# A change to a kernel

A Trainium2 kernel in Tile. Each change is traced through the code before it is run; then its result is given, and at the end why.

## The inputs

From the reference program:

~~~python
D_MODEL = 2048
BATCH = 1
SEQ = 256
DEPTH = 1
PLE_DIM = 256
D_FF = 5632
RET_HEADS = 8
RET_DK = 128
RET_DV = 256
RET_CHUNK = 128
RET_THETA = 10000.0
ATT_HEADS = 16
ATT_KV_HEADS = 4
ATT_DH = 64
WINDOW = 128
ATT_BLOCK = 128
ROPE_THETA = 500000.0
ROPE_DIMS = ATT_DH // 4
LN_EPS = 1e-5
GN_EPS = 1e-5
RET_QK = RET_HEADS * RET_DK
RET_V = RET_HEADS * RET_DV
ATT_Q = ATT_HEADS * ATT_DH
ATT_KV = ATT_KV_HEADS * ATT_DH
IN_SIZES = (RET_QK, RET_QK, RET_V, RET_V, ATT_Q, ATT_KV, ATT_KV, D_MODEL, D_MODEL)
D_IN = sum(IN_SIZES)
SPLIT_POINTS = tuple(int(v) for v in np.cumsum(IN_SIZES)[:-1])
kernel_name = "hybrid_retention_swa_sink_macaron_deepnorm"
_drawn_inputs = setup_inputs
def setup_inputs(seed: int = 0) -> dict:
    key = jax.random.key(seed)
    ks = jax.random.split(key, 20)
    f32 = jnp.float32
    beta = (8.0 * DEPTH) ** -0.25
    def nrm(k, shape, scale):
        return jax.random.normal(k, shape, f32) * scale
    x = jax.random.normal(ks[0], (BATCH, SEQ, D_MODEL), f32)
    p = jax.random.normal(ks[1], (DEPTH, BATCH, SEQ, PLE_DIM), f32)
    offset = jax.random.randint(ks[2], (BATCH, 1), 0, 4096, dtype=jnp.int32)
    positions = offset + jnp.arange(SEQ, dtype=jnp.int32)[None, :]
    ln_g = 1.0 + nrm(ks[3], (DEPTH, 4, D_MODEL), 0.02)
    ln_b = nrm(ks[4], (DEPTH, 4, D_MODEL), 0.02)
    w_ffn1_gu = nrm(ks[5], (DEPTH, D_MODEL, 2 * D_FF), D_MODEL ** -0.5)
    w_ffn1_down = nrm(ks[6], (DEPTH, D_FF, D_MODEL), beta * D_FF ** -0.5)
    w_in = nrm(ks[7], (DEPTH, D_MODEL, D_IN), D_MODEL ** -0.5)
    ret_gn_g = 1.0 + nrm(ks[8], (DEPTH, RET_V), 0.02)
    att_sinks = nrm(ks[9], (DEPTH, ATT_HEADS), 1.0)
    w_ret_out = nrm(ks[10], (DEPTH, RET_V, D_MODEL), RET_V ** -0.5)
    w_att_out = nrm(ks[11], (DEPTH, ATT_Q, D_MODEL), ATT_Q ** -0.5)
    w_mix_out = nrm(ks[12], (DEPTH, D_MODEL, D_MODEL), beta * D_MODEL ** -0.5)
    w_ffn2_gu = nrm(ks[13], (DEPTH, D_MODEL, 2 * D_FF), D_MODEL ** -0.5)
    w_ffn2_down = nrm(ks[14], (DEPTH, D_FF, D_MODEL), beta * D_FF ** -0.5)
    w_ple_gate = nrm(ks[15], (DEPTH, D_MODEL, D_MODEL), D_MODEL ** -0.5)
    w_ple_proj = nrm(ks[16], (DEPTH, PLE_DIM, D_MODEL), beta * PLE_DIM ** -0.5)
    return {"x": x, "p": p, "positions": positions, "ln_g": ln_g, "ln_b": ln_b,
            "w_ffn1_gu": w_ffn1_gu, "w_ffn1_down": w_ffn1_down, "w_in": w_in,
            "ret_gn_g": ret_gn_g, "att_sinks": att_sinks, "w_ret_out": w_ret_out,
            "w_att_out": w_att_out, "w_mix_out": w_mix_out, "w_ffn2_gu": w_ffn2_gu,
            "w_ffn2_down": w_ffn2_down, "w_ple_gate": w_ple_gate, "w_ple_proj": w_ple_proj}
def setup_inputs(seed=0):
    import zlib
    import numpy as np
    out = dict(_drawn_inputs(seed))
    spreads = {}
    factors = {}
    for name, (base, spread) in spreads.items():
        noise = np.random.default_rng([zlib.crc32(name.encode()), seed]).standard_normal(out[name].shape)
        drawn = base * np.exp(spread * noise) if base else spread * noise
        out[name] = __import__('jax').numpy.asarray(drawn.astype(out[name].dtype))
    for name, factor in factors.items():
        out[name] = (out[name] * factor).astype(out[name].dtype)
    return out
~~~

## The kernel

This version passes the check below. Parts that the changes do not touch are left out, as marked.

~~~python
from contextlib import ExitStack
import concourse.bass as bass
import concourse.tile as tile
from concourse import mybir
from concourse._compat import with_exitstack
from concourse.masks import make_identity
F32 = mybir.dt.float32
F32R = mybir.dt.float32r
I32 = mybir.dt.int32
AF = mybir.ActivationFunctionType
ALU = mybir.AluOpType
PSUM = bass.MemoryType.PSUM
P = 128
S = 256
D = 2048
FF = 5632
HR, DK, DV = 8, 128, 256
HA, HKV, DH = 16, 4, 64
WINDOW = 128
ALPHA = 2.0**0.25
LN_EPS = 1e-5
GN_EPS = 1e-5
KD = D // P
KF = FF // P
HELD_MIX, HELD_END = 6, 8
FRONT = 6
FRONT_PAIRS = 3
HELD_PAIRS = 3
SLOTS = 46
SEVEN = (0, 1, 2)
SEVEN_DOWN = (6, 7, 8, 9)
BIG = 3.0e38
MAGIC = 12582912.0
INV_2PI = 0.15915494309189535
TWO_PI = (6.283203125, -1.7814338207244873e-05, -3.4824552130885422e-09, 2.489120021209601e-13)
@with_exitstack
def layer(ctx: ExitStack, tc: tile.TileContext, io):
    nc = tc.nc
    sync, act, dve, pool, pe = nc.sync, nc.scalar, nc.vector, nc.gpsimd, nc.tensor
    const = ctx.enter_context(tc.tile_pool(name="const", bufs=1))
    big = ctx.enter_context(tc.tile_pool(name="big", bufs=1))
    slots = ctx.enter_context(tc.tile_pool(name="slots", bufs=SLOTS))
    small = ctx.enter_context(tc.tile_pool(name="small", bufs=3))
    dram = ctx.enter_context(tc.tile_pool(name="dram", bufs=1, space=bass.MemoryType.DRAM))
    psum = ctx.enter_context(tc.tile_pool(name="psum", bufs=8, space=PSUM))
    def bank(name):
        return psum.tile([P, 512], F32, tag="ps", name=name)
    def banks(name):
        return [bank(name + str(j)) for j in range(2)]
    def slot(shape, dt, name):
        return slots.tile(shape, dt, tag="slot", name=name)
    def half(name):
        return slot([P, 2, 256], F32, name)
    plan = []
    def chunk_of(key):
        name, at = key[0], key[1:]
        if name.endswith("_gu"):
            j, gu, c = at
            w = io[name][2 * j : 2 * j + 2, gu, c // 2, :, c % 2 * 2 : c % 2 * 2 + 2, :]
            return w.rearrange("g p k n -> p g (k n)")
        if name[-1] == "2":
            j, c = at
            w = io[name[:-1]][j : j + 2, c // 2, :, c % 2 * 2 : c % 2 * 2 + 2, :]
            return w.rearrange("g p k n -> p g (k n)")
        return io[name][at]
    def split(dst_hi, dst_lo, src, lo_engine=None):
        act.copy(dst_hi, src)
        (lo_engine or dve).tensor_tensor(dst_lo, src, dst_hi, ALU.subtract)
    class Chunk:
        def __init__(self, key, pieces=1, queue=None):
            src = chunk_of(key)
            self.key, self.paired = key, key[0].endswith("_gu") or key[0][-1] == "2"
            self.name = "_".join(map(str, key))
            self.raw = slot(list(src.shape), F32, "r" + self.name)
            n = src.shape[2] // pieces
            self.parts = [slice(j * n, j * n + n) for j in range(pieces)]
            for at in self.parts:
                (queue or sync).dma_start(self.raw[:, :, at], src[:, :, at])
        def make_hi(self):
            self.hi, self.lo = (slot(list(self.raw.shape), F32R, w + self.name) for w in "hl")
        def make_part(self, at):
            split(self.hi[:, :, at], self.lo[:, :, at], self.raw[:, :, at])
        def make(self):
            self.make_hi()
            split(self.hi, self.lo, self.raw)
        def of(self, v, kk):
            if self.paired:
                return v.rearrange("p g (k n) -> p g k n", k=2)[:, :, kk, :]
            return v[:, kk, :]
        def columns(self, kk):
            return self.of(self.hi, kk), self.of(self.lo, kk)
    class Single:
        loads, makes, keeps, time = 1, 2, 2, 12
        def __init__(self, key):
            self.key = key
        def load(self, **how):
            self.chunk = Chunk(self.key, **how)
        def make(self):
            self.chunk.make()
    class Seven:
        loads, makes, keeps, time = 3, 6, 7, 18
        def __init__(self, key, other):
            self.key, self.other = key, other
        def load(self):
            self.a = a = Chunk(self.key)
            src = chunk_of(self.other)
            self.u, self.b = (slot([P, 2, 512], F32, w + a.name) for w in "ux")
            def shaped(x):
                return x.rearrange("p (g n) -> p g n", g=2) if a.paired else x
            self.shaped = shaped
            (b11, _), (b12, b22) = (
                [a.of(x, e) for e in range(2)] for x in (chunk_of(self.key), src)
            )
            for e in range(2):
                sync.dma_start(shaped(self.u[:, e]), b12)
            sync.dma_start(shaped(self.b[:, 0]), b22)
            pool.dma_start(shaped(self.u[:, 0]), b11, accum_op=ALU.add)
            pool.dma_start(shaped(self.u[:, 1]), b22, accum_op=ALU.add)
        def make(self):
            a, u, shaped = self.a, self.u, self.shaped
            nm = a.name
            b11, b21 = a.of(a.raw, 0), a.of(a.raw, 1)
            v = slot([P, 2, 512], F32, "v" + nm)
            t3, t2, t4 = (shaped(x) for x in (u[:, 1], v[:, 0], v[:, 1]))
            dve.tensor_tensor(t2, b11, t3, ALU.add)
            dve.tensor_tensor(t4, t2, b21, ALU.add)
            def parted(name, x):
                hi, lo = (slot([P, 2, 512], F32R, w + name + nm) for w in "hl")
                split(hi, lo, x)
                return [(hi[:, e], lo[:, e]) for e in range(2)]
            a.make()
            self.b11, self.b21 = a.columns(0), a.columns(1)
            both = slot([P, 2, 512], F32R, "b" + nm)
            self.b22 = both[:, 0], both[:, 1]
            split(both[:, 0], both[:, 1], self.b[:, 0])
            self.t1, self.t3 = parted("u", u)
            self.t2, self.t4 = parted("v", v)
    loaded, ready = [], []
    room = {"slots": 0, "used": 0, "ahead": 45, "far": 90}
    def fill():
        while True:
            queued = sum(u.time for u in ready)
            left = room["slots"] - room["used"]
            if loaded and queued < room["ahead"] and loaded[0].makes <= left:
                u = loaded.pop(0)
                u.make()
                room["used"] += u.keeps - u.loads
                ready.append(u)
                continue
            first = loaded[0] if loaded else plan[0] if plan else None
            queued += sum(u.time for u in loaded)
            if plan and queued < room["far"] and plan[0].loads + first.makes <= left:
                u = plan.pop(0)
                u.load()
                room["used"] += u.loads
                loaded.append(u)
                continue
            return
    def take(key):
        if not ready:
            fill()
        u = ready.pop(0)
        assert u.key == key, (u.key, key)
        return u
    def done(u):
        room["used"] -= u.keeps
        fill()
    def slots_for_weights(n):
        room["slots"] = n
    side = []
    lazy = []
    idle = lambda: None
    def run_side(n=1):
        for _ in range(n):
            if side:
                side.pop(0)()
        if lazy and next(lazy[0], "end") == "end":
            lazy.pop(0)
    def features_chunk(key, n_k, rhs, ps):
        c, chunks = key[-1], n_k // 4
        u = take(key)
        hi, lo = u.chunk.hi, u.chunk.lo
        def high(kk):
            k = 4 * c + kk
            for f in range(2):
                pe.matmul(
                    ps[f], hi[:, kk, f * P : (f + 1) * P], rhs(k),
                    start=k == 0, stop=k == n_k - 1,
                )
        def low(kk):
            k = 4 * c + kk
            for f in range(2):
                pe.matmul(
                    ps[f][:, :S], lo[:, kk, f * P : (f + 1) * P], rhs(k)[:, :S],
                    start=False, stop=False,
                )
        for kk in range(3):
            high(kk)
        if c < chunks - 1:
            high(3)
            for kk in range(4):
                low(kk)
        else:
            for kk in range(4):
                low(kk)
            high(3)
        done(u)
        run_side()
    def features_out(groups, n_k, rhs, before=None):
        for c in range(n_k // 4):
            if before is not None:
                before(c)
            for key, ps in groups:
                features_chunk(key + (c,), n_k, rhs, ps)
    class Sum:
        def __init__(self, ap, n):
            self.ap, self.n, self.left = ap, n, n
        def add(self, left, right):
            (ah, al), (bh, bl) = left, right
            o = self.ap
            if len(bh.shape) == 3:
                o = o.rearrange("p (g n) -> p g n", g=2)
            first = self.left == self.n
            self.left -= 1
            pe.matmul(o, al, bh, start=first, stop=False)
            pe.matmul(o, ah, bh, start=False, stop=False)
            pe.matmul(o, ah, bl, start=False, stop=self.left == 0)
    def half_of(a, t):
        return tuple(x[:, t * P : (t + 1) * P] for x in a)
    def tokens_chunk(chunk, k0, lhs, sums, ts, kks=(0, 1)):
        for t in ts:
            for kk in kks:
                sums[t].add(half_of(lhs(k0 + kk), t), chunk.columns(kk))
    def tokens_out(key, n_k, lhs, ps, n=512, before=None):
        nk = 1024 // n
        sums = [Sum(ps[t][:, :n], n_k) for t in range(2)]
        for c in range(n_k // nk):
            u = take(key + (c,))
            tokens_chunk(u.chunk, c * nk, lhs, sums, (0, 1), range(nk))
            done(u)
            run_side()
    def block_units(units, keys):
        for kind, p in units:
            if kind == "P":
                plan.extend(Single(keys(n, p)) for n in range(2))
            else:
                plan.append(Seven(keys(0, p), keys(1, p)))
    def block(name, units, keys, lhs, forms, sums, fold, before=None):
        sevens = [p for kind, p in units if kind == "S"]
        if sevens:
            p1, p6, p7, q5 = (Sum(bank(f"{name}s{j}"), len(sevens)) for j in range(4))
        for j, (kind, p) in enumerate(units):
            if before is not None:
                before(j)
            if kind == "P":
                for n in range(2):
                    u = take(keys(n, p))
# ... lines 258 to 278 left out
    def seven_forms(full, hi, lo):
        a11, a21 = (full[:, 0::2, t * P : (t + 1) * P] for t in range(2))
        a12, a22 = (full[:, 1::2, t * P : (t + 1) * P] for t in range(2))
        raw = slot([P, 8, P], F32, "sums")
        f5, f6, f7, f3 = (raw[:, 2 * j : 2 * j + 2, :] for j in range(4))
        dve.tensor_tensor(f5, a21, a22, ALU.subtract)
        dve.tensor_tensor(f7, a11, a21, ALU.subtract)
        dve.tensor_tensor(f6, f5, a11, ALU.subtract)
        dve.tensor_tensor(f3, a12, f6, ALU.add)
        split(hi, lo, raw)
        return lambda e: [(hi[:, 2 * j + e, :], lo[:, 2 * j + e, :]) for j in range(4)]
    def seven_common(p1, p6, p7, q5):
        e, w = slot([P, 2, 512], F32, "eve"), slot([P, 2, 512], F32, "evw")
        act.copy(e[:, 0], p1)
        dve.tensor_tensor(w[:, 0], e[:, 0], p6, ALU.add)
        dve.tensor_tensor(e[:, 1], w[:, 0], p7, ALU.add)
        dve.tensor_tensor(w[:, 0], q5, w[:, 0], ALU.subtract)
        dve.tensor_tensor(w[:, 1], q5, e[:, 1], ALU.subtract)
        return e, w
    def plan_features(keys, n_k):
        for c in range(n_k // 4):
            for key in keys:
                plan.append(Single(key + (c,)))
    def plan_tokens(key, n_k, nk=2):
        for c in range(n_k // nk):
            plan.append(Single(key + (c,)))
    def paired_out(key, n_k, lhs, ps, before=None):
        sums = [Sum(ps[t], n_k) for t in range(2)]
        for c in range(n_k // 2):
            if before is not None and c % 2 == 0:
                before(c // 2)
            u = take(key + (c,))
            tokens_chunk(u.chunk, 2 * c, lhs, sums, (0, 1))
            done(u)
            run_side()
# ... lines 314 to 329 left out
    def rsqrt(dst, var, n, eps):
        v = small.tile([P, 2, n], F32, tag=f"nv{n}", name="nv")
# ... lines 332 to 335 left out
        s = small.tile([P, n], I32, tag=f"ns{n}", name="ns")
        dve.tensor_scalar(s, v[:, 0].bitcast(I32), 1, None, ALU.logical_shift_right)
        y = small.tile([P, n], I32, tag=f"ny{n}", name="ny")
        dve.tensor_scalar(y, s, -1.0, float(0x5F3759DF - 2**31), ALU.mult, ALU.add)
        def square(cur, w, name):
            b = small.tile([P, n], F32, tag=f"nb{n}", name=name)
            if n == 1:
                dve.tensor_scalar(b, cur, cur, w, ALU.mult, ALU.mult)
            else:
                dve.tensor_tensor(b, cur, cur, ALU.mult)
                dve.tensor_tensor(b, b, w, ALU.mult)
            return b
        y0 = y.bitcast(F32)
        h = square(y0, v[:, 0], "nh")
        q = small.tile([P, n], F32, tag=f"nq{n}", name="nq")
        dve.scalar_tensor_tensor(q, h, 10.0 / 3.0, h, ALU.subtract, ALU.mult)
        y1 = small.tile([P, n], F32, tag=f"nc{n}", name="ncur")
        dve.scalar_tensor_tensor(y1, q, 5.0, y0, ALU.add, ALU.mult)
        b = square(y1, v[:, 1], "nb")
        dve.scalar_tensor_tensor(dst, b, 3.0, y1, ALU.subtract, ALU.mult)
    def ln_vectors(i):
        out = []
        for name in ("ln_g", "ln_b"):
            for hf in range(2):
                v = slot([P, 1024], F32, f"{name}{i}_{hf}")
                sync.dma_start(
                    v, io[name][0, i : i + 1, hf * 1024 : (hf + 1) * 1024].broadcast_to([P, 1024])
                )
                out.append(v)
        return out[:2], out[2:]
    def ln_stats(stats, i, t, eps):
        mv = small.tile([P, 2], F32, tag="mv", name=f"mv{i}{t}")
        dve.bn_aggr(mv, stats.rearrange("p a b -> p (a b)"))
        rstd = small.tile([P, 1], F32, tag="rstd", name=f"rstd{i}{t}")
        rsqrt(rstd, mv[:, 1:2], 1, eps)
        return mv, rstd
    def ln_normal(y, t, mv, rstd, g, b, k0, nk):
        x = y[k0 // 4][:, t, k0 % 4 * P : (k0 % 4 + nk) * P]
        at = slice(k0 % 8 * P, (k0 % 8 + nk) * P)
        dve.scalar_tensor_tensor(x, x, mv[:, 0:1], g[k0 // 8][:, at], ALU.subtract, ALU.mult)
        dve.scalar_tensor_tensor(x, x, rstd, b[k0 // 8][:, at], ALU.mult, ALU.add)
    def ln_turn(y, t, i, new, k0, nk, keep=None):
        ps = bank(f"lnps{i}{t}{k0}").rearrange("p (a b) -> p a b", a=4)[:, :nk]
        for j in range(nk):
            k = k0 + j
            pe.transpose(ps[:, j, :], y[k // 4][:, t, k % 4 * P : (k % 4 + 1) * P], ident)
        if keep is not None:
            full = keep[:, k0 % 4 : k0 % 4 + nk, t * P : (t + 1) * P]
            act.copy(full, ps)
            ps = full
        dst = new[:, k0 : k0 + nk, :]
        split(dst[:, :, t * P : (t + 1) * P], dst[:, :, S + t * P : S + (t + 1) * P], ps)
    class Norm:
        def __init__(self, cols, sums, combine, y, stats, i, eps, keepers=(), away=None):
            self.cols, self.sums, self.combine, self.y, self.stats = cols, sums, combine, y, stats
            self.i, self.eps, self.away = i, eps, away
            self.keep = {g: slot([P, 4, S], F32, f"keep{i}{g}") for g in keepers}
            self.mvr = {}
        def columns(self, t, n):
            sl = self.y[self.cols[n]][:, t]
            self.combine(sl, self.sums[t][n].ap)
            dve.bn_stats(self.stats[:, t, self.cols[n], :], sl)
        def normal(self, t):
            self.columns(t, len(self.cols) - 1)
            self.mvr[t] = ln_stats(self.stats[:, t], self.i, t, self.eps)
            for k0 in (0, 2):
                ln_normal(self.y, t, *self.mvr[t], *self.vectors, k0, 2)
        def more(self, t, c):
            ln_normal(self.y, t, *self.mvr[t], *self.vectors, 4 * c, 4)
        def turn(self, t, c):
            args = self.y, t, self.i, self.new
            if c < 3:
                self.more(t, c + 1)
            if c == 0:
                for k0 in (0, 2):
                    ln_turn(*args, k0, 2, self.keep.get(c))
            else:
                ln_turn(*args, 4 * c, 4, self.keep.get(c))
        def run(self, steps, lhs, turns):
            self.vectors = ln_vectors(self.i)
            if self.i < 2:
                raw, pt = slot([P, 2, S], F32, "praw"), slot([P, 2, 512], F32R, "pt")
                sync.dma_start(raw, io["pT"])
                split(pt[:, :, :S], pt[:, :, S:], raw)
                p_parts.append(pt)
            self.new = big.tile([P, KD, 512], F32R, tag="ht", name=f"ht{self.i}")
            per = len(steps) // len(self.cols)
            def of_columns(t, j):
                if (j + 1) % per == 0 and j + 1 < len(steps):
                    self.columns(t, j // per)
            def between(n):
                for c, when in enumerate(turns):
                    if n == when:
                        self.turn(0, c)
            held_out(steps, lhs, self.sums, of_columns, lambda: self.normal(0), between)
            self.normal(1)
        def put_away(self):
            if self.away is not None:
                for c in range(4):
                    sync.dma_start(self.away[c], self.y[c])
        def first(self, steps, lhs, sums, turns):
            def hook(n):
                for c, when in enumerate(turns):
                    if n == when:
                        self.turn(1, c)
            kept = []
            for j, (key, k0, n) in enumerate(steps):
                u = take(key)
                kept.append(u)
                tokens_chunk(u.chunk, k0, lhs, [sums[t][n] for t in range(2)], (0,))
                fill()
                hook(j + 1)
            for j, (key, k0, n) in enumerate(steps):
                tokens_chunk(kept[j].chunk, k0, lhs, [sums[t][n] for t in range(2)], (1,))
                done(kept[j])
                hook(len(steps) + j + 1)
            self.put_away()
    def block_stats(stats, y, col):
        for t in range(2):
            dve.bn_stats(stats[:, t, col, :], y[col][:, t])
    def load_columns(src, col, name):
        v = slot([P, 2, 512], F32, f"{name}{col}")
        sync.dma_start(v, src[col])
        return v
    pp = {}
    p_parts = []
    def put_by(blks):
        pt = p_parts.pop()
        lhs = lambda k: (pt[:, k, :S], pt[:, k, S:])
        done_blks = []
        for blk in blks:
            u = take(("w_pp", blk, 0))
            ps = banks(f"pp{blk}")
            tokens_chunk(u.chunk, 0, lhs, [Sum(b, 2) for b in ps], (0, 1))
            done(u)
            done_blks.append((blk, ps))
        for blk, ps in done_blks:
            v = slot([P, 2, 512], F32, f"pps{blk}")
            for t in range(2):
                act.copy(v[:, t], ps[t])
            pp[blk] = dram.tile([P, 2, 512], F32, name=f"ppd{blk}")
            sync.dma_start(pp[blk], v)
    ident = const.tile([P, P], F32, name="ident")
    make_identity(nc, ident)
    cst = const.tile([P, 6], F32, name="cst")
    newton = cst[:, 4:6]
    mask = const.tile([P, 384], F32, name="mask")
    gn = const.tile([P, KD], F32, name="gn")
    sink = const.tile([P, HA], F32, name="sink")
    trig = []
    ht = big.tile([P, KD, 512], F32R, tag="ht", name="xt")
    def load_constants():
        act.dma_start(cst, io["cst"])
        act.dma_start(mask, io["mask"])
        act.dma_start(gn, io["gn"])
        act.dma_start(sink, io["att_sinks"].broadcast_to([P, HA]))
    x_columns = [
        io["x"][0, :, c * 512 : (c + 1) * 512].rearrange("(t p) n -> p t n", t=2) for c in range(4)
    ]
    rows = {i: [dram.tile([P, 2, 512], F32, name=f"y{i}{c}") for c in range(4)] for i in range(2)}
    def rotary_tables():
        pos_i = slot([P, S], I32, "pos_i")
        act.dma_start(pos_i, io["positions"].broadcast_to([P, S]))
        pos = slot([P, S], F32, "pos")
        yield
        dve.tensor_copy(pos, pos_i)
        table = slot([P, 4, S], F32, "trig")
        trig.extend(table[:, j, :] for j in range(4))
        cos_r, sin_r, cos_a, sin_a = trig
        for inv, sgn, cos, sin, nm in ((0, 2, cos_r, sin_r, "r"), (1, 3, cos_a, sin_a, "a")):
            w = slot([P, 4, S], F32, "rot" + nm)
            ang, n, na, nb = (w[:, j, :] for j in range(4))
            dve.tensor_scalar(ang, pos, cst[:, inv : inv + 1], None, ALU.mult)
            dve.tensor_scalar(n, ang, INV_2PI, MAGIC, ALU.mult, ALU.add)
            dve.tensor_scalar(n, n, MAGIC, None, ALU.subtract)
            dve.tensor_scalar(na, n, 1.0 / 2048.0, MAGIC, ALU.mult, ALU.add)
            dve.tensor_scalar(na, na, MAGIC, 2048.0, ALU.subtract, ALU.mult)
            dve.tensor_tensor(nb, n, na, ALU.subtract)
            yield
            for who, j in ((na, 0), (nb, 0), (na, 1), (nb, 1), (na, 2), (nb, 2), (na, 3)):
                dve.scalar_tensor_tensor(ang, who, -TWO_PI[j], ang, ALU.mult, ALU.add)
                if who is nb:
                    yield
            yield
            dve.tensor_scalar(n, ang, 3.1415925, -3.1415925, ALU.min, ALU.max)
            yield
            act.activation(nb, n, AF.Sin)
            yield
            dve.tensor_scalar(sin, nb, cst[:, sgn : sgn + 1], None, ALU.mult)
            dve.tensor_scalar(na, ang, 1.5707963267948966, None, ALU.add)
            dve.tensor_scalar(n, na, 3.141592653589793, -6.283185307179586, ALU.is_gt, ALU.mult)
            dve.tensor_tensor(na, na, n, ALU.add)
            dve.tensor_scalar(na, na, 3.1415925, -3.1415925, ALU.min, ALU.max)
            yield
            act.activation(cos, na, AF.Sin)
            yield
    def gu_units(j):
        if j == 0:
            return [("P", p) for p in range(KD // 2)]
        plain = [("P", p) for p in range(KD // 2) if p not in SEVEN]
        out = plain[: len(plain) - len(SEVEN)]
        for a, p in zip(SEVEN, plain[len(plain) - len(SEVEN) :]):
            out += [("S", a), p]
        return out
    def gu_keys(name, j):
        return lambda n, p: (name + "_gu", j, n, p)
    def down_units():
        first = []
        for g in range(KF // 4):
            first += [("S" if g in SEVEN_DOWN else "P", 2 * g), ("P", 2 * g + 1)]
        plain = [p for p in range(KF // 2) if p // 2 not in SEVEN_DOWN]
        second = [("P", p) for p in plain[:2]]
        rest = plain[2:]
        for g in SEVEN_DOWN:
            for e in range(2):
                second += [("S", 2 * g + e), ("P", rest.pop(0))]
        return first, second + [("P", p) for p in rest[:-HELD_PAIRS]], rest[-HELD_PAIRS:]
    def down_keys(name, b):
        return lambda n, p: (name + "_down", 2 * b + n, p)
    def plan_ffn(name):
        for j in range(KF // 4):
            block_units(gu_units(j), gu_keys(name, j))
        first, second, held = down_units()
        block_units(first, down_keys(name, 0))
        block_units(second, down_keys(name, 1))
        plan.extend(Single(down_keys(name, 1)(n, p)) for n in range(2) for p in held)
    def ffn(name, i, ht, norm, keep, residual, keepers, away):
        slots_for_weights(6 if i == 0 else 24)
        rhs = lambda k: (ht[:, k, :S], ht[:, k, S:])
        raws = []
        made = {}
        def forms(p):
            return made[p // 2](p % 2)
        def turned(j, v):
            raw = slot([P, 4, S], F32, f"{name}a{j}")
            raws.append(raw)
            ps = banks(f"{name}t{j}")
            for k in range(4):
                for t in range(2):
                    at = slice(k % 2 * S + t * P, k % 2 * S + t * P + P)
                    pe.transpose(ps[k // 2][:, at], v[:, t, k * P : (k + 1) * P], ident)
            for h in range(2):
                act.copy(raw[:, 2 * h : 2 * h + 2], ps[h].rearrange("p (b n) -> p b n", b=2))
        acts = {}
        def convert(g):
            hi, lo = (slot([P, 4, S], F32R, f"{name}a{w}{g}") for w in "hl")
            split(hi, lo, raws[g])
            acts[g] = hi, lo
        for j in range(KF // 4):
            pg, pu = banks(f"{name}g{j}"), banks(f"{name}u{j}")
            units = gu_units(j)
            plain = len(units) - sum(kind == "S" for kind, p in units)
            n_of = {(0, 0): KD, (0, 1): KD, (1, 0): KD, (1, 1): KD}
            for kind, p in units:
                if kind == "S":
                    for at in ((0, 0), (0, 1), (1, 0)):
                        n_of[at] -= 1
                    n_of[1, 1] -= 2
            sums = [[Sum((pg, pu)[n][t], n_of[t, n]) for n in range(2)] for t in range(2)]
            got = []
            if norm is not None and j == 0:
                front, units = units[:FRONT_PAIRS], units[FRONT_PAIRS:]
                steps = [(gu_keys(name, 0)(n, p), 2 * p, n) for _, p in front for n in range(2)]
                norm.first(steps, rhs, sums, (2, 3, 4, 6))
            def before(u, j=j, offset=KD // 2 - len(units)):
                u += offset
                if j == 0 and norm is None and u % 2 == 0:
                    first_chunk(u // 2)
                    if u == 6:
                        slots_for_weights(24)
                    if u == 2:
                        load_constants()
                        lazy.append(rotary_tables())
                if j == 0 and u == 7:
                    for g in sorted({p // 2 for p in SEVEN}):
                        hi, lo = (slot([P, 8, P], F32R, f"{name}f{w}{g}") for w in "hl")
                        made[g] = seven_forms(keep[g], hi, lo)
                if j == KF // 4 - 1 and u in (4, 6):
                    convert(u // 2 - 2)
            block(f"{name}{j}", units, gu_keys(name, j), rhs, forms, sums, lambda *a: got.extend(seven_common(*a)), before)
            if got:
                g, v = got
                for x, ps in ((g, pg), (v, pu)):
                    for t in range(2):
                        dve.tensor_tensor(x[:, t], x[:, t], ps[t], ALU.add)
                act.activation(g, g, AF.Silu)
                dve.tensor_tensor(v, g, v, ALU.mult)
            else:
                v = slot([P, 2, 512], F32, f"{name}v{j}")
                for t in range(2):
                    act.activation(v[:, t], pg[t], AF.Silu)
                for t in range(2):
                    dve.tensor_tensor(v[:, t], v[:, t], pu[t], ALU.mult)
            later(2, lambda j=j, v=v: turned(j, v))
        stats = small.tile([P, 2, 4, 6], F32, tag="stats", name=name + "st", bufs=1)
        def others(n):
            slots_for_weights(SLOTS - 4 - n)
        lhs = lambda k: tuple(a[:, k % 4, :] for a in acts[k // 4])
        y = {}
        space = big.tile([P, 2 * len(SEVEN_DOWN), 8, P], F32R, tag="ht", name=name + "forms")
        made = {}
        first, second, held = down_units()
        n_of = {}
        for b, units in enumerate((first, second + [("P", p) for p in held])):
            s = sum(kind == "S" for kind, p in units)
            n_of[b] = {(t, n): KF - (2 * s if t and n else s) for t in range(2) for n in range(2)}
        def fold(b):
            def f(*a):
                e, w = seven_common(*a)
                for x, v in ((y[2 * b], e), (y[2 * b + 1], w)):
                    dve.scalar_tensor_tensor(x, x, 2.0 * ALPHA, v, ALU.mult, ALU.add)
            return f
        def before_unit(u):
            g = u // 2 + 2
            others(2 * KF // 4 - max(0, KF // 4 - 1 - g) + (2 if u >= 10 else 0))
            if u % 2 == 0:
                if 2 <= u < 2 + 2 * len(SEVEN_DOWN):
                    at = u // 2 - 1
                    made[SEVEN_DOWN[at]] = seven_forms(raws[SEVEN_DOWN[at]], space[:, 2 * at], space[:, 2 * at + 1])
                if g < KF // 4:
                    convert(g)
            if u in (11, 12):
                y[u - 11] = load_columns(residual, u - 11, name + "y")
        pn = [banks(f"{name}d{n}") for n in range(2)]
        sums = [[Sum(pn[n][t], n_of[0][t, n]) for n in range(2)] for t in range(2)]
        block(f"{name}d0", first, down_keys(name, 0), lhs, forms, sums, fold(0), before_unit)
        for n in range(2):
            for t in range(2):
                dve.tensor_tensor(y[n][:, t], y[n][:, t], pn[n][t], ALU.add)
        for n in range(2):
            block_stats(stats, y, n)
        last = {}
        for at, (kind, p) in enumerate(second + [("P", p) for p in held]):
            last[p // 2] = at
        def before_unit(u):
            others(4 + 2 * sum(at >= u for at in last.values()))
            if u in (12, 13):
                y[u - 10] = load_columns(residual, u - 10, name + "y")
        pt_ = [banks(f"{name}e{t}") for t in range(2)]
        sums = [[Sum(pt_[t][n], n_of[1][t, n]) for n in range(2)] for t in range(2)]
        block(f"{name}d1", second, down_keys(name, 1), lhs, forms, sums, fold(1), before_unit)
        slots_for_weights(24)
        steps = [(down_keys(name, 1)(n, p), 2 * p, n) for n in range(2) for p in held]
        def combine(sl, p):
            dve.tensor_tensor(sl, sl, p, ALU.add)
        norm = Norm((2, 3), sums, combine, y, stats, i, 4 * LN_EPS, keepers, away)
        norm.run(steps, lhs, (8, 9, 11, 12))
        return norm
    def joined(ps, name, dst=None):
        lo = half(name + "lo")
        v = half(name + "v") if dst is None else dst
        for f in range(2):
            act.copy(lo[:, f], ps[f][:, S:])
            dve.tensor_tensor(v[:, f], ps[f][:, :S], lo[:, f], ALU.add)
        return v
    def rotate(ps, name, dst, cos, sin, shuffle):
        q = joined(ps, name)
        qs = half(name + "sh")
        dve.stream_shuffle(qs, q, shuffle)
        c, s = (v[:, None, :].broadcast_to([P, 2, S]) for v in (cos, sin))
        pool.tensor_tensor(q, q, c, ALU.mult)
        pool.tensor_tensor(qs, qs, s, ALU.mult)
        pool.tensor_tensor(dst, q, qs, ALU.add)
    SH_R = [(i + 16) % 32 for i in range(32)]
    SH_A = [i + 8 if i < 8 else i - 8 if i < 16 else i for i in range(32)]
    def plan_mixers():
        plan_tokens(("w_rv", 0), KD)
        for grp in range(8):
            plan_features([("w_in_f", grp)], KD)
        for blk in range(1, 4):
            plan_tokens(("w_rv", blk), KD)
        for grp in range(8, 16, 2):
            plan_tokens(("w_in_f2", grp), KD)
        for grp in range(16, 21):
            plan_features([("w_in_f", grp)], KD)
        plan_tokens(("w_av",), KD, nk=4)
        for grp in range(21, 37, 2):
            plan_tokens(("w_in_f2", grp), KD)
        for j in range(0, 8, 2):
            plan_tokens(("w_ret2", j), KD)
            plan_tokens(("w_att2", j), KD // 2)
        for blk in range(4):
            plan_tokens(("w_mix", blk), KD)
    def later(n, job):
        for j in range(n):
            if len(side) <= j:
                side.append(idle)
        side.insert(n, job)
    def mixers(ht, norm, residual, keepers, away):
        slots_for_weights(24)
        cos_r, sin_r, cos_a, sin_a = trig
        rhs = lambda k: (ht[:, k, :S], ht[:, k, S:])
        both_halves = lambda k: ht[:, k, :]
        rq = [slot([P, 4, S], F32, f"rq{j}") for j in range(2)]
        rk = [slot([P, 4, S], F32, f"rk{j}") for j in range(2)]
        def rotated(grp, ps):
            who = (rq, rk)[grp // 4][grp % 4 // 2]
            rotate(ps, f"rr{grp}", who[:, grp % 2 * 2 : grp % 2 * 2 + 2, :], cos_r, sin_r, SH_R)
        rv = []
        def values(blk, ps):
            v = slot([P, 2, 512], F32, f"rvs{blk}")
            act.copy(v[:, 0], ps[0])
            dve.tensor_copy(v[:, 1], ps[1])
            rv.append(v)
        ps = banks("rv0")
# ... lines 741 to 763 left out
        def ret1(h):
            def f():
                q, k = rq[h // 4][:, h % 4, :], rk[h // 4][:, h % 4, :]
                ps = bank(f"rs{h}").rearrange("p (a b) -> p a b", a=2)
                pe.matmul(ps[:, 0, :S], k[:, :P], q, start=True, stop=True)
                pe.matmul(ps[:, 1, :P], k[:, P:], q[:, P:], start=True, stop=True)
                s = slot([P, 384], F32, f"rsc{h}")
                d = decay[h // 2][:, h % 2, :]
                dve.tensor_tensor(s[:, :S], ps[:, 0, :S], d[:, :S], ALU.mult)
                dve.tensor_tensor(s[:, S:], ps[:, 1, :P], d[:, S:], ALU.mult)
                keep["s", h] = s
            return f
        def ret2(h):
            def f():
                s = keep.pop(("s", h))
                v = rv[h // 2][:, :, h % 2 * DV : h % 2 * DV + DV]
                ps = bank(f"ro{h}").rearrange("p (a b) -> p a b", a=2)
# ... lines 781 to 783 left out
                st = small.tile([P, 2, 6], F32, tag="gst", name=f"gst{h}")
                mv = small.tile([P, 2, 2], F32, tag="gmv", name=f"gmv{h}")
# ... lines 786 to 790 left out
        def ret2b(h):
            def f():
                ps, mv = keep.pop(("m", h))
                rs = small.tile([P, 2], F32, tag="grs", name=f"grs{h}")
                rsqrt(rs, mv[:, :, 1], 2, GN_EPS)
                o = half(f"ron{h}")
                for t in range(2):
                    dve.tensor_scalar(
                        o[:, t], ps[:, t, :DV], mv[:, t, 0:1], rs[:, t : t + 1], ALU.subtract, ALU.mult
                    )
                keep["o", h] = o
            return f
        def ret2c(h):
            def f():
                o = keep["o", h]
                pool.tensor_tensor(o, o, gate_v[h], ALU.mult)
            return f
        def ret3(h):
            def f():
                o = keep.pop(("o", h))
                ps = bank(f"rt{h}").rearrange("p (a b) -> p a b", a=2)
                for e in range(2):
                    for t in range(2):
                        pe.transpose(ps[:, e, t * P : (t + 1) * P], o[:, t, e * P : (e + 1) * P], ident)
                keep["r", h] = ps
            return f
        def ret3b(h):
            def f():
                ps = keep.pop(("r", h))
                ret_t[h] = slot([P, 2, 512], F32R, f"rett{h}")
                for e in range(2):
                    gk = gn[:, 2 * h + e : 2 * h + e + 1]
                    hi, lo = ret_t[h][:, e, :S], ret_t[h][:, e, S:]
                    act.mul(hi, ps[:, e, :S], gk)
                    dve.scalar_tensor_tensor(lo, ps[:, e, :S], gk, hi, ALU.mult, ALU.subtract)
            return f
# ... lines 827 to 853 left out
        for j in range(5):
            ps = banks(f"aqk{j}")
            features_out([(("w_in_f", grp), ps)], KD, both_halves)
            grp += 1
            dst = akv[:, 0:2, :] if j == 4 else aq[j // 2][:, j % 2 * 2 : j % 2 * 2 + 2, :]
            rotate(ps, f"ra{j}", dst, cos_a, sin_a, SH_A)
        ps = banks("av")
        tokens_out(("w_av",), KD, rhs, ps, n=256)
        for t in range(2):
            dve.tensor_copy(akv[:, 2 + t, :], ps[t][:, :S])
        assert not side or len(side) < 3
        run_side(len(side))
        att_t = []
        def att1(m):
            def f():
# ... lines 869 to 876 left out
                mx = small.tile([P, 2, 2], F32, tag="amx", name=f"amx{m}")
# ... lines 878 to 884 left out
                nm = small.tile([P, 2, 2], F32, tag="anm", name=f"anm{m}")
                dve.tensor_scalar(nm, mx, -1.0, None, ALU.mult)
                es = small.tile([P, 2, 2], F32, tag="aes", name=f"aes{m}")
# ... lines 888 to 890 left out
        def att1b(m):
            def f():
                s, nm, es = keep["a", m]
                act.activation(es, es, AF.Exp)
                sm = small.tile([P, 2, 2], F32, tag="asm", name=f"asm{m}")
                for t in range(2):
                    for e in range(2):
                        x = s[:, e, :P] if t == 0 else s[:, e, P:]
                        act.activation(
                            x, x, AF.Exp, bias=nm[:, t, e : e + 1], accum_out=sm[:, t, e : e + 1]
                        )
                keep["b", m] = sm
            return f
        def att1c(m):
            def f():
                (s, nm, es), sm = keep.pop(("a", m)), keep.pop(("b", m))
                dve.tensor_tensor(sm, sm, es, ALU.add)
                dve.reciprocal(sm, sm)
                for t in range(2):
                    for e in range(2):
                        x = s[:, e, :P] if t == 0 else s[:, e, P:]
                        dve.tensor_scalar(x, x, sm[:, t, e : e + 1], None, ALU.mult)
                keep["p", m] = s
            return f
        def att2(m):
            def f():
                s = keep.pop(("p", m))
                ps = banks(f"at{m}")
                for e in range(2):
                    for j in range(3):
                        pe.transpose(ps[e][:, j * P : (j + 1) * P], s[:, e, j * P : (j + 1) * P], ident)
                pt = slot([P, 2, 384], F32, f"apt{m}")
                for e in range(2):
                    act.copy(pt[:, e], ps[e][:, :384])
                keep["pt", m] = pt
            return f
        def att3(m):
            def f():
                pt = keep.pop(("pt", m))
                c = m // 4
                ps = banks(f"ao{m}")
# ... lines 932 to 945 left out
        for m in range(8):
            side.append(att1(m))
            side.append(att1b(m))
            side.append(att3(m - 1) if m else idle)
            side.append(att1c(m))
            side.append(idle)
# ... lines 952 to 955 left out
        for j in range(8):
# ... lines 957 to 960 left out
            for t in range(2):
                act.copy(sig[-1][:, t], ps[t])
        run_side(len(side))
        mix_t = []
        y = {}
        def of_pairs(v, k):
            a = v[k // 2][:, k % 2, :]
            return a[:, :S], a[:, S:]
        def turned(v, kk):
            mt = slot([P, 2, 512], F32R, f"mixt{len(mix_t)}")
            mix_t.append(mt)
            ps = bank(f"mxt{len(mix_t)}").rearrange("p (a b) -> p a b", a=2)
            for j in range(2):
                for t in range(2):
                    pe.transpose(ps[:, j, t * P : (t + 1) * P], v[:, t, (kk + j) * P : (kk + j + 1) * P], ident)
            split(mt[:, :, :S], mt[:, :, S:], ps)
# ... lines 977 to 990 left out
        stats = small.tile([P, 2, 4, 6], F32, tag="stats", name="mixst", bufs=1)
        def combine(sl, p):
            dve.scalar_tensor_tensor(sl, sl, ALPHA, p, ALU.mult, ALU.add)
# ... lines 994 to 1003 left out
        ps = banks("mo3")
# ... lines 1005 to 1016 left out
    def embedding(ht, norm, y):
        slots_for_weights(24)
        stats = small.tile([P, 2, 4, 6], F32, tag="stats", name="plst", bufs=1)
        def finish(blk, ps, sg, t):
            sl = y[blk][:, t]
            act.activation(sg[:, t], ps, AF.Sigmoid)
            dve.tensor_tensor(sg[:, t], sg[:, t], pp[blk][:, t], ALU.mult)
            dve.scalar_tensor_tensor(sl, sl, ALPHA, sg[:, t], ALU.mult, ALU.add)
            dve.bn_stats(stats[:, t, blk, :], sl)
        def last_norm(t, mv, rstd):
            rows = io["out"][0, t * P : (t + 1) * P]
            for c in range(4):
                ln_normal(y, t, mv, rstd, g, b, 4 * c, 4)
                at = slice(c * 512, c * 512 + 512)
                (act if t and c % 2 else sync).dma_start(rows[:, at], y[c][:, t])
        lhs = lambda k: (ht[:, k, :S], ht[:, k, S:])
        for blk in range(4):
# ... lines 1034 to 1058 left out
            def first_done():
                finish(3, pgs[0], sg, 0)
                last_norm(0, *ln_stats(stats[:, 0], 3, 0, LN_EPS))
# ... lines 1062 to 1065 left out
    def first_chunk(c):
        if c == 0:
            load_x_chunk(0)
            fill()
        if c < 3:
            load_x_chunk(c + 1)
    x_parts = {}
    def load_x_chunk(c):
        raw = slot([P, 4, S], F32, f"xraw{c}")
        x_parts[c] = raw
        pieces = 4 if c == 0 else 1
        parts = [slice(j * 4 // pieces, (j + 1) * 4 // pieces) for j in range(pieces)]
        for at in parts:
            sync.dma_start(raw[:, at], io["xT"][c][:, at])
        if c == 0:
            u = plan.pop(0)
            u.load(pieces=2, queue=act)
            u.chunk.make_hi()
            room["used"] += u.keeps
            ready.append(u)
        for j, at in enumerate(parts):
# ... lines 1087 to 1090 left out
    with tc.manual_schedule():
        warm = small.tile([P, 1], F32, tag="nc1", name="warm")
# ... lines 1093 to 1099 left out
        for blk in range(4):
            plan_tokens(("w_pg", blk), KD)
        kept = sorted({p // 2 for p in SEVEN})
        norm = ffn("f1", 0, ht, None, x_parts, x_columns, (), rows[0])
        put_by((0, 1))
# ... lines 1105 to 1109 left out
def kernel(**inputs):
# ... lines 1111 to 1115 left out
    def by_columns(w, n_k):
        k, n = w.shape
        return put(w.reshape(k // 512, 4, 128, n // 256, 256).transpose(3, 0, 2, 1, 4))
    def by_tokens(w, n=512):
        k, cols = w.shape
        nk = 1024 // n
        return put(w.reshape(k // (128 * nk), nk, 128, cols // n, n).transpose(3, 0, 2, 1, 4))
    def gu(w):
        return put(
            w.reshape(4, 4, 128, 2, FF // 256, 256).transpose(4, 3, 0, 2, 1, 5)
        )
# ... lines 1127 to 1131 left out
    half_of = lane % 32 // 16
    order = lane // 32 * 16 + lane % 16 + 64 * half_of
    rq, rk = (w.reshape(D, HR, DK)[:, :, order].reshape(D, HR * DK) for w in (rq, rk))
    heads = np.array([[8 * c + i, 8 * c + 4 + i] for c in range(2) for i in range(4)]).ravel()
    aq = aq.reshape(D, HA, DH)[:, heads].reshape(D, HA * DH)
    w_att = a["w_att_out"][0].reshape(HA, DH, D)[heads].reshape(HA * DH, D)
    f32 = np.float32
    def inverse_frequencies(theta, half):
        e = (np.arange(half, dtype=f32) / f32(half)).astype(np.float64)
        return f32(1) / np.power(np.float64(f32(theta)), e).astype(f32)
# ... lines 1142 to 1185 left out
    io = {
        k[3:]: nc.dram_tensor(k, v.shape, mybir.dt.from_np(v.dtype), kind="ExternalInput").ap()
        for k, v in arrays.items()
    }
    io["out"] = nc.dram_tensor("out_h", (1, S, D), F32, kind="ExternalOutput").ap()
# ... lines 1191 to 1195 left out
~~~

## The check

Each version is built for the chip and then run in the instruction-level simulator with its race detector on. The run must end, and the outputs must be finite and agree with the reference within bounds. A version can fail by a data race, a semaphore race, a deadlock, NaN or inf, wrong values, a read of memory that it has not written, or a refusal by the build. The simulator fills memory that was never written with NaN and refuses most reads of bytes that still belong to an earlier tile. Tile gives a tile its slot at its first write; tiles of one tag take their slots in the order in which the code first writes them, while other ready work may be reordered; a deadlock over slots is found when the kernel is built.

## Change 1, to the kernel above

~~~diff
--- before.py
+++ after.py
@@ -27,7 +27,7 @@
 FRONT_PAIRS = 3
 HELD_PAIRS = 3
 SLOTS = 46
-SEVEN = (0, 1, 2)
+SEVEN = (0, 1, 2, 3)
 SEVEN_DOWN = (6, 7, 8, 9)
 BIG = 3.0e38
 MAGIC = 12582912.0
@@ -533,10 +533,9 @@
         if j == 0:
             return [("P", p) for p in range(KD // 2)]
         plain = [("P", p) for p in range(KD // 2) if p not in SEVEN]
-        out = plain[: len(plain) - len(SEVEN)]
-        for a, p in zip(SEVEN, plain[len(plain) - len(SEVEN) :]):
-            out += [("S", a), p]
-        return out
+        a, b = list(SEVEN), plain
+        order = "PPSSPSSP"
+        return [("S", a.pop(0)) if kind == "S" else b.pop(0) for kind in order]
     def gu_keys(name, j):
         return lambda n, p: (name + "_gu", j, n, p)
     def down_units():
~~~

### Trace

1. The diff, hunk by hunk.
 - Hunk 1: `SEVEN` becomes `(0, 1, 2, 3)`. It feeds `gu_units`, the `made` loop in `ffn`, `kept`, the `n_of` counts and the length of `sevens` in `block`.
 - Hunk 2: `gu_units(j)` for j > 0 returns a fixed order, `"PPSSPSSP"`. It changes the unit order in `plan`, the slots of tag `slot`, and the number of adds into the PSUM banks of tag `ps`.

2. The list itself. `KD // 2` is 8, so `plain` is `[("P",4),("P",5),("P",6),("P",7)]` and `a` is `[0,1,2,3]`. The order has four P and four S. The conditional yields a tuple either way, because `b.pop(0)` already is one. Result: P4, P5, S0, S1, P6, S2, S3, P7. Both lists are local copies, so the call in `plan_ffn` and the one in `ffn` agree, and the assert `u.key == key` in `take` sees one order. Every p in 0..7 occurs once.

3. Does unit 3 have its left-hand forms? `forms(p)` is `made[p // 2](p % 2)`; p = 3 needs `made[1](1)`. The loop `for g in sorted({p // 2 for p in SEVEN})` gives 0 and 1, as for the old set {0, 0, 1}. `seven_forms` builds both e = 0 and e = 1 (`2 * j + e`, eight rows of `raw`). For e = 1 of group 1, `full[:, 0::2]` and `full[:, 1::2]` pick local k 2 and 3, that is k = 6, 7: p = 3. The bytes are written at j = 0, u = 7, before j = 1 reads them.

4. Does `keep[1]` exist for both calls? In the first FFN it is `x_parts`, filled by `load_x_chunk` for c = 0..3. In the second, `kept` is still `[0, 1]`, so the `Norm` keepers keep their number. No tile is added, and those forms still take four slots.

5. Accumulation counts. For j ≥ 1, `n_of` starts at 16 and four S units leave 12, 12, 12 and 8 for (1,1). By those decrements a P gives two adds to each sum and an S one to three of them: 4·2 + 4·1 = 12, and 4·2 = 8 for (1,1). So `stop=self.left == 0` falls on the last add of each. `Sum(bank, len(sevens))` counts 4, in step with four S units on the same scale as three before. The S branch of `block` is left out, so its individual matmuls are not visible; the counts it relies on come from `units` throughout. The first unit P4 writes all four plain banks, so each gets its `start=True` there.

6. PSUM pressure: `pg`, `pu` and four S banks make 8, all the buffers; `turned` wants 2 more. `later(2, ...)` places `turned` at the third `run_side`. P4 and P5 bring four such calls if `block` calls it once per taken Single, as `tokens_out` and `paired_out` do. Thus the transposes come before S0, which is at index 2 in both orders. The S banks' first writes therefore follow those of `turned`, whose banks are freed by the two `act.copy`. The last S is at index 6 in both orders. Does SS without a P between need more banks? No: both accumulate in the same four.

7. Weight slots. A Seven loads 3, and `make` adds `v`, `hi`/`lo`, `both` and two `parted` pairs. `a.raw`, `b`, `u` and `v` fall free along the way, leaving 7 (`keeps`). The peak is within loads + makes = 9. With `room["slots"]` at 24: S0 in use 7, S1 ready 7, leaving 10, so P6 (1 + 2) fits. If S2 heads `loaded` with 4 left, `loaded[0].makes <= left` holds it back until `done`. Can `take` find nothing ready? A load needs `plan[0].loads + first.makes <= left`, so room for the first make always survives, and `done` only enlarges it. The pop cannot meet an empty list from this.

8. Other slots late in gu: 24 for weights, 4 forms, 10 `raws`, 1 `trig`, `convert` net 2, `eve` and `evw` 2: 43 of 46. None changes with the fourth S unit here: the weight budget is capped by `room`, and the forms are still those of groups 0 and 1. The end transition still finishes on P7, and the down units are unchanged.

9. DMA accumulate: each new S writes `u` from sync, then adds with `pool.dma_start(..., accum_op=ALU.add)`. The Trainium skill requires accumulating DMAs to issue from GpSimd and wait for the earlier write. Pool issues here, and the accesses name the same tile `u`, which Tile orders.

10. Side work: `run_side` runs fewer times per j, perhaps 12 against 13; `turned` needs 3. `convert(0)` and `convert(1)` at j = 10 read old `raws`. The rotary generator ends a little later, long before the mixers.

11. Numerics: a fourth subproduct step per gu block adds float32 cancellation error of the size already present, with hi/lo terms kept.

12. Forecast: no fault found. The riskiest new access is S3 reading `made[1](1)`, closed by `sorted({p // 2 for p in SEVEN})` and the eight rows of `seven_forms`. Residual doubt lies in the unseen part of `block` and the error bound.

Verdict before the run: it passes the check (chance of passing: 85 in 100).

### Result

The version passed the check. It also gave the right result on a Trainium2 chip.

## Why change 1 passed

A near version deadlocked:

~~~text
DeadlockException: Deadlock detected!
Tile f1t00_645 (needed by I-647, InstMatmult from kernel.py::576) is waiting for a slot of tag 'ps' of pool 'psum' (bufs=8); all of that tag's slots are held by f11s0_552, f11s1_553, f11s2_554, f11s3_555, f1g10_548, f1g11_549, f1u10_550, f1u11_551.
If the tiles on a line above must be live at the same time, raise bufs= for their tag or give some of them another tag.
  line 1191, in kernel: with tile.TileContext(nc) as tc:
~~~

From that version to this one:

~~~diff
--- before.py
+++ after.py
@@ -534,8 +534,7 @@
             return [("P", p) for p in range(KD // 2)]
         plain = [("P", p) for p in range(KD // 2) if p not in SEVEN]
-        out = plain[: len(plain) - len(SEVEN)]
-        for a, p in zip(SEVEN, plain[len(plain) - len(SEVEN) :]):
-            out += [("S", a), p]
-        return out
+        a, b = list(SEVEN), plain
+        order = "PPSSPSSP"
+        return [("S", a.pop(0)) if kind == "S" else b.pop(0) for kind in order]
     def gu_keys(name, j):
         return lambda n, p: (name + "_gu", j, n, p)
~~~

The rule is in the code: tag `ps` has `bufs=8`, and inside `block` each gu block can hold four plain banks (`pg`, `pu`) plus four subproduct banks `s0` to `s3`. That is all eight. The previous block's `turned` job needs two more. It is queued by `later(2, ...)`, so it sits behind two earlier entries in `side` and is traced at the third `run_side`.

`order = "PPSSPSSP"` keeps this right. P4 and P5 come first and write only the four plain banks, so `turned` gets two of the remaining four before S0 first writes the subproduct banks. Its `act.copy` reads then free those two.

In the near version `len(plain) - len(SEVEN)` is 4 - 4 = 0, so `plain[:0]` is empty and the order is S0, P4, S1, P5, and so on. S0 writes `f11s0` to `f11s3`, and S0 and P4 write the `f1g1` and `f1u1` banks. The message lists exactly these eight as holders while `f1t00_645`, the transposes of block 0, waits. Those holders still need later matmuls in PE order, behind the transposes, so none is released. With three in `SEVEN`, the old slice left P3 and P4 in front, which protected the same code.

The run passed in the simulator and gave the right result on a chip.

The trace in hindsight. Step 6 decided it: eight banks, two more for `turned`, and two P units ahead of S0. Its count of `run_side` calls rests on the left-out part of `block`; the message agrees with the bank count.

Step 7 is right that the peak stays within 9: `load` and `make` write 3 + 8 = 11 distinct tiles, but in code order `a.raw`, `b` and `u` have had their last reads before the last `parted` pair is written, so at most 8 are live at once. One sentence of it is false. "room for the first make always survives": the load test uses `first.makes`, so a Seven loaded behind a Single is tested as 3 + 2 and its own 6 is not reserved.

Step 4's `keep` for the second FFN rests on left-out lines. The result settles the open doubts about `block` and the error bound.

To carry over. When a reorder or a longer list changes which unit opens a block, count the PSUM banks already written at the point where a deferred job is traced, since that job needs free banks of the same tag before the holders finish.
